# A change to a kernel

A Trainium2 kernel in Tile. Each change is traced through the code before it is run; then its result is given, and at the end why.

## The inputs

From the reference program:

~~~python
D_MODEL = 1024
BATCH = 1
SEQ = 512
DEPTH = 2
MLA_HEADS = 8
MLA_NOPE = 64
MLA_ROPE = 32
MLA_V = 64
Q_LORA = 384
KV_LORA = 256
ROPE_BASE = 10000.0
DSA_HEADS = 8
DSA_DIM = 64
IDX_HEADS = 8
IDX_DIM = 32
TOPK_MAX = 256
D_MIX = MLA_HEADS * MLA_V + DSA_HEADS * DSA_DIM
N_EXPERTS = 16
N_GROUPS = 4
EXPERTS_PER_GROUP = N_EXPERTS // N_GROUPS
TOP_K_EXPERTS = 2
GROUP_SCORE_K = 2
D_FF_EXPERT = 512
ALPHA = (2.0 * DEPTH) ** 0.25
BETA = (8.0 * DEPTH) ** -0.25
Q_BLOCK = 128
LN_EPS = 1e-5
RMS_EPS = 1e-6
SPLIT_SIZES = (Q_LORA, KV_LORA, MLA_ROPE, DSA_HEADS * DSA_DIM, DSA_DIM, DSA_DIM,
               IDX_HEADS * IDX_DIM, IDX_DIM, IDX_HEADS)
SPLIT_POINTS = tuple(int(v) for v in np.cumsum(SPLIT_SIZES)[:-1])
IN_COLS = int(sum(SPLIT_SIZES))
DSA_V_START = int(sum(SPLIT_SIZES[:5]))
kernel_name = 'hybrid_mla_dsa_grouped_moe_deepnorm'
_drawn_inputs = setup_inputs
def setup_inputs(seed: int = 0) -> dict:
    key = jax.random.key(seed)
    ks = jax.random.split(key, 20)
    f32 = jnp.float32
    nrm = lambda k, shape, s: jax.random.normal(k, shape, f32) * s
    col_scale = np.ones((IN_COLS,), np.float32)
    col_scale[DSA_V_START:DSA_V_START + DSA_DIM] = BETA
    w_in = nrm(ks[1], (DEPTH, D_MODEL, IN_COLS), D_MODEL ** -0.5) * jnp.asarray(col_scale)
    return {
        'x': jax.random.normal(ks[0], (BATCH, SEQ, D_MODEL), f32),
        'w_in': w_in,
        'q_norm_g': 1.0 + nrm(ks[2], (DEPTH, Q_LORA), 0.02),
        'w_q_up': nrm(ks[3], (DEPTH, Q_LORA, MLA_HEADS * (MLA_NOPE + MLA_ROPE)), Q_LORA ** -0.5),
        'kv_norm_g': 1.0 + nrm(ks[4], (DEPTH, KV_LORA), 0.02),
        'w_uk': nrm(ks[5], (DEPTH, KV_LORA, MLA_HEADS * MLA_NOPE), KV_LORA ** -0.5),
        'w_uv': nrm(ks[6], (DEPTH, KV_LORA, MLA_HEADS * MLA_V), BETA * KV_LORA ** -0.5),
        'w_o': nrm(ks[7], (DEPTH, D_MIX, D_MODEL), BETA * D_MIX ** -0.5),
        'ln1_g': 1.0 + nrm(ks[8], (DEPTH, D_MODEL), 0.02),
        'ln1_b': nrm(ks[9], (DEPTH, D_MODEL), 0.02),
        'router_w': nrm(ks[10], (D_MODEL, N_EXPERTS), D_MODEL ** -0.5),
        'router_bias': nrm(ks[11], (N_EXPERTS,), 0.01),
        'w_gate': nrm(ks[12], (DEPTH, N_EXPERTS, D_MODEL, D_FF_EXPERT), BETA * D_MODEL ** -0.5),
        'w_up': nrm(ks[13], (DEPTH, N_EXPERTS, D_MODEL, D_FF_EXPERT), BETA * D_MODEL ** -0.5),
        'w_down': nrm(ks[14], (DEPTH, N_EXPERTS, D_FF_EXPERT, D_MODEL), BETA * D_FF_EXPERT ** -0.5),
        'ln2_g': 1.0 + nrm(ks[15], (DEPTH, D_MODEL), 0.02),
        'ln2_b': nrm(ks[16], (DEPTH, D_MODEL), 0.02),
    }
def setup_inputs(seed=0):
    import zlib
    import numpy as np
    out = dict(_drawn_inputs(seed))
    spreads = {}
    factors = {'q_norm_g': 8.0, 'kv_norm_g': 8.0, 'router_bias': 3.895}
    for name, (base, spread) in spreads.items():
        noise = np.random.default_rng([zlib.crc32(name.encode()), seed]).standard_normal(out[name].shape)
        drawn = base * np.exp(spread * noise) if base else spread * noise
        out[name] = __import__('jax').numpy.asarray(drawn.astype(out[name].dtype))
    for name, factor in factors.items():
        out[name] = (out[name] * factor).astype(out[name].dtype)
    return out
~~~

## The kernel

This version passes the check below. Parts that the changes do not touch are left out, as marked.

~~~python
import numpy as np
from contextlib import ExitStack
import concourse.bass as bass
import concourse.tile as tile
from concourse import mybir
from concourse._compat import with_exitstack
F32 = mybir.dt.float32
BF = mybir.dt.bfloat16
F16 = mybir.dt.float16
F32R = mybir.dt.float32r
I32 = mybir.dt.int32
AF = mybir.ActivationFunctionType
OP = mybir.AluOpType
AX = mybir.AxisListType
L, T, D = 2, 512, 1024
NT = T // 128
NE, FF = 16, 512
ALPHA = (2.0 * L) ** 0.25
CAP = 128
BIG = 1e30
NU4, NX1, NU5, NBIG, NHL = 8, 4, 2, 12, 4
POOL_EVERY = 4
LOWER = 1500
LATE = NE - 2
QAT = 1
LAG = 2
AHEAD = 5
HEADS = "m0 m1d0 m2d1 m3d2 d3"
# ... lines 29 to 32 left out
N_COLT = 13
_C = {}
_off = 0
for _n, _w in (("id", 128), ("cs", 512), ("cm", 512), ("dist", 512), ("d0", 128), ("ones", 128),
               ("lt", 16), ("gw", 16), ("tok2", 4), ("slope", 8), ("rkr", 128)):
# ... lines 38 to 45 left out
def make_consts():
# ... lines 47 to 67 left out
    lt = (np.arange(4)[None, :] < np.arange(4)[:, None]).astype(np.float32)
# ... lines 69 to 74 left out
def block_kernel(ctx, tc, xT0, x0, win, wqk, wuv, wo, gvec, lnp, rw, rb, wgu, wdn, consts, stripd, rowsd, out):
    nc = tc.nc
    PS = bass.MemoryType.PSUM
    cst = ctx.enter_context(tc.tile_pool(name="cst", bufs=1))
    big = ctx.enter_context(tc.tile_pool(name="big", bufs=NBIG))
    hlp = ctx.enter_context(tc.tile_pool(name="hlp", bufs=NHL))
    sl = ctx.enter_context(tc.tile_pool(name="sl", bufs=1))
    sm = ctx.enter_context(tc.tile_pool(name="sm", bufs=2))
    psp = ctx.enter_context(tc.tile_pool(name="psp", bufs=1, space=PS))
    drm = ctx.enter_context(tc.tile_pool(name="drm", bufs=1, space=bass.MemoryType.DRAM))
    cn = cst.tile([128, NKEEP], F32, name="cn")
    strip = cst.tile([128, 512], BF, name="strip")
# ... lines 87 to 92 left out
    def C(name, a=0, b=None):
        o, w = _C[name]
        return cn[:, o + a:o + (w if b is None else b)]
    ident = C("id")
# ... lines 97 to 102 left out
        nc.sync.dma_start(rbt, bass.AP(tensor=rb.tensor, offset=rb.offset, ap=[[0, 128], [1, NE]]))
        nc.vector.tensor_scalar(rbt, rbt, 0.5, None, op0=OP.add)
    def u4(name, dt=F32):
        return sl.tile([128, 1024], dt, name=name, tag="u4", bufs=NU4)
    def x4(name, dt=F32):
        return sl.tile([128, 1024], dt, name=name, tag="x4", bufs=NX1)
    def u4p(name, dt=F32):
        t = u4(name, dt)
        return t[:, :512], t[:, 512:]
# ... lines 112 to 114 left out
    def u5(name):
        return sl.tile([128, 1280], F32, name=name, tag="u5", bufs=NU5)
    def h2(name, dt=F32):
        return sl.tile([128, 512], dt, name=name, tag="h2", bufs=2)
    def ps(tag):
        return psp.tile([128, 512], F32, name=tag, bufs={"mm": 4, "tr": 2, "pv": 2}[tag])
    def bigt(dt=F32):
        return big.tile([128, 2048], dt, name="big")
    nlo = [0]
    def split(hi, lo, src, eng=None):
        i = nc.scalar.copy(hi, src).ins
        (eng or nc.vector).tensor_sub(lo, src, hi.bitcast(F32))
        return i
    def copy_rows(out, src):
        nc.sync.dma_start(out.bitcast(F32), src.bitcast(F32))
    def granule(raw, g, eng=None):
        if eng is None:
            nlo[0] += 1
            eng = nc.gpsimd if nlo[0] % POOL_EVERY == 0 else nc.vector
        t = hlp.tile([128, 2, 1024], F32R, name="hl")
        split(t[:, 0], t[:, 1], raw[:, g * 1024:(g + 1) * 1024], eng)
        return t[:, 0], t[:, 1]
    mhalf = cst.tile([128, 8], F32, name="mhalf")
    nc.vector.memset(mhalf, -0.5)
# ... lines 139 to 188 stand in the diff
    x1d = drm.tile([T, D], F32, name="x1d")
    def mm3(p, wh, wl, xh, xl, first, last):
        n = len(wh)
        for k in range(n):
            nc.tensor.matmul(p, wh[k], xh[k], start=(first and k == 0), stop=False)
            nc.tensor.matmul(p, wh[k], xl[k], start=False, stop=False)
        for k in range(n):
            nc.tensor.matmul(p, wl[k], xh[k], start=False, stop=(last and k == n - 1))
    def load_win(l, s, wraw):
        w = bigt()
# ... lines 199 to 220 stand in the diff
            return done.pop(ct)
        def weights(ct, eng=None):
            w = granule(raw(ct // 2), ct % 2, eng or (nc.gpsimd if ct >= 3 else None))
# ... lines 224 to 233 stand in the diff
            with tc.issue_after(last_load[0]):
                nc.sync.dma_start(rkr, consts[:, NKEEP:])
        else:
            nc.sync.dma_start(rkr, consts[:, NKEEP:])
        p = proj(T_S)
        S, SR = u4p("S")
        nc.scalar.copy(S, p)
        nc.vector.tensor_mul(SR[64:128], p[64:128], C("cs")[64:128])
        ik4, ikl = u4p("ik", F32R)
        split(ik4[0:32], ikl[0:32], p[0:32])
        for j, k in ((1, ikl), (2, ik4), (3, ikl)):
            copy_rows(ik4[32 * j:32 * (j + 1)], k[0:32])
        iq = [bigt(F32R)[:, :1536].rearrange("p (h t) -> p h t", h=4) for _ in range(2)]
# ... lines 247 to 262 left out
        p = ps("mm")
# ... lines 264 to 275 left out
        for i in range(1, NT):
# ... lines 277 to 280 left out
                p = ps("mm")
# ... lines 282 to 296 left out
            src = acc
            for _ in range(16):
# ... lines 299 to 301 left out
                src = work
# ... lines 303 to 338 left out
        for i in range(4):
# ... lines 340 to 348 left out
            if i == 0:
                p = ps("pv")
                for j, q in enumerate((sqk[0], sqq[0])):
                    for t in range(NT):
                        nc.tensor.matmul(p[:, j * 4 + t:j * 4 + t + 1], q[:, t * 128:(t + 1) * 128], C("ones", 0, 1),
                                         start=True, stop=True)
# ... lines 355 to 357 left out
                rs, _ = rsqrt(ms, 8, "rms")
# ... lines 359 to 362 left out
                    p = ps("pv")
# ... lines 364 to 366 left out
                        nc.tensor.matmul(p[:, t * 128:(t + 1) * 128], C("ones"), dg, start=True, stop=True)
# ... lines 368 to 376 left out
            nc.vector.tensor_mul(c[b:b + 64], C("cs")[b:b + 64], bc[1][b:b + 64])
# ... lines 378 to 382 left out
        for t in range(NT):
            p = ps("mm")
            xs = [[ckv[k][j][:, t * 128:(t + 1) * 128] for k in range(2)] for j in range(2)]
            ws = [[w[:, 512 * k:512 * (k + 1)] for k in range(2)] for w in (wvh, wvl)]
# ... lines 387 to 395 left out
        ch, cl = ([bigt(F32R).rearrange("p (k t) -> p k t", k=8) for _ in range(2)] for _ in range(2))
# ... lines 397 to 410 left out
                p = ps("mm")
# ... lines 412 to 429 left out
        def pv(p, pt, val, s, j):
# ... lines 431 to 439 left out
                p = ps("mm")
                mm3(p, *zip(*(wq(2 * hp + s, k) for k in range(3))), *zip(*qg), True, True)
                nc.vector.tensor_mul(qs[hp][s], p, cto if s else cte)
        def latent(hp):
            p = ps("mm")
            ws = [[w[:, 512 * k + hp * 128:512 * k + (hp + 1) * 128] for k in range(2)] for w in wuk]
# ... lines 446 to 448 left out
            po = ps("pv")
# ... lines 450 to 458 left out
        def sparse(hp):
            po = ps("pv")
            for s in range(2):
# ... lines 462 to 483 left out
                pv(po, pt, lambda kb: dvt[:, kb, :], s, 4 + hp)
                yield
        queries(0)
        for order in HEADS.split():
# ... lines 488 to 491 left out
                if s == QAT and len(qs) < 4:
                    queries(len(qs))
        wos = []
        for i in range(4):
# ... lines 496 to 502 stand in the diff
                                    gv[:, l, 5 + 8 * j:13 + 8 * j][:, :, None].to_broadcast([128, 8, NE]), op=OP.mult)
        p = ps("pv")
        for k in range(8):
            nc.tensor.matmul(p[:, :2 * NE], C("ones"), wgb[:, k], start=(k == 0), stop=(k == 7))
        c01 = sm.tile([128, 2 * NE], F32, name="c01", bufs=1)
        nc.scalar.copy(c01, p[:, :2 * NE])
        R = route_tiles()
        lg = sm.tile([128, NT * NE], F32, name="lg", bufs=1)
        zs = [u4("z") for _ in range(NT)]
        for t in range(2):
            nc.sync.dma_start(zs[t], x_dram[t * 128:(t + 1) * 128, :])
        pre = {("gu", 0): load_gu(l, 0), ("gu", 1): [], ("gu", 2): [], "x1": []}
        gr, pp = {}, {}
        def mix(t, k, ii=(0, 1)):
            if k == 0:
                pp[t] = [ps("mm"), ps("mm")]
            if t % 2 == 0:
                gr[t // 2, k] = granule(wos[k // 2], k % 2)
            wh, wl = gr[t // 2, k]
# ... lines 522 to 547 stand in the diff
                t, k = 2 * ((s - LAG) // 8) + 1, (s - LAG) % 8
                mix(t, k)
                if t == 1 and k == 7:
                    half(1, 0)
                    half(1, 1)
                    norm(1)
                    nc.sync.dma_start(zs[3], x_dram[3 * 128:, :])
                    pre["gu", 1] = load_gu(l, 1)
                    pre["xg"] = xg_tile(), xg_tile()
                    route(R, lg, 0, 2)
# ... lines 558 to 560 left out
                half(t, 0)
                half(t, 1)
                norm(t)
            if t == 0 and k == 7:
# ... lines 565 to 570 stand in the diff
            half(3, i)
        norm(3)
        route(R, lg, 2, 4)
        return R, pre
    def xg_tile():
        t = u5("xg")[:, :D]
        with tc.issue_after(last_mask[0].ins):
            nc.gpsimd.memset(t, 0.0)
        return t
    def load_gu(l, e, part=None, after=None):
        ws = []
        for k in range(4) if part is None else (part,):
            w = bigt()
            i = nc.sync.dma_start(w, wgu[l, e, :, 2048 * k:2048 * (k + 1)]).ins
            if after is not None:
                tc.add_manual_dep(i, after.name, mybir.DependencyInfo(mybir.DependencyClass.Sync,
                                                                      mybir.DependencyReason.DATA),
                                  reason="small transfers first")
            ws.append(w)
        return ws if part is None else ws[0]
    def load_wd(l, e):
        ws = []
# ... lines 593 to 597 left out
    def route_tiles():
        W = NT * NE
        R = {n: sm.tile([128, W], F32, name="r_" + n, bufs=1) for n in ("pos", "a2", "gm")}
        R["sel"] = sm.tile([128, W], BF, name="r_sel", bufs=1)
        R["gates"] = sm.tile([128, 2 * NT], F32, name="r_gates", bufs=1)
        R["cmi"] = sm.tile([128, 1], I32, name="r_cmi", bufs=1)
        R["rv"] = sm.tile([128, NT * NE], F16, name="r_rv", bufs=1)
# ... lines 605 to 608 left out
    def route(R, lg, ta, tb):
        n = tb - ta
        W = n * NE
        cs = slice(ta * NE, tb * NE)
        def st(m=W):
            t = R["scr"][:, R["o"]:R["o"] + m]
            R["o"] += m
# ... lines 616 to 619 left out
            return t.rearrange("p (g a b) -> p g a b", a=4, b=4)
        def v16(t):
            return t.rearrange("p (g a) -> p g a", a=16)
        G = 4 * n
# ... lines 624 to 630 stand in the diff
        pr = st(G * 6).rearrange("p (g j) -> p g j", j=6)
        nc.vector.tensor_add(pr[:, :, 0:3], b4[:, :, 0:3], b4[:, :, 1:4])
        nc.vector.tensor_add(pr[:, :, 3:5], b4[:, :, 0:2], b4[:, :, 2:4])
        nc.vector.tensor_add(pr[:, :, 5:6], b4[:, :, 0:1], b4[:, :, 3:4])
        gs = st(G)
        nc.vector.reduce_max(gs, pr, axis=AX.X)
        gs4 = gs.rearrange("p (t g) -> p t g", t=n)
        mx = st(n)
        nc.vector.reduce_max(mx, gs4, axis=AX.X)
        ge = st(G)
        ge4 = ge.rearrange("p (t g) -> p t g", t=n)
        nc.vector.tensor_tensor(ge4, gs4, mx[:, :, None].to_broadcast([128, n, 4]), op=OP.is_equal)
        nc.vector.tensor_mul(ge, ge, C("gw", 0, G))
        nc.vector.reduce_max(mx, ge4, axis=AX.X)
        nc.vector.tensor_tensor(ge4, ge4, mx[:, :, None].to_broadcast([128, n, 4]), op=OP.is_equal)
        t1, t2 = st(4 * W), st(4 * W)
        lt = C("lt")[:, None, :].to_broadcast([128, G, 16])
# ... lines 648 to 651 left out
        nc.vector.tensor_mul(v16(t1), v16(t1), lt)
        nc.vector.tensor_max(t1, t1, t2)
        rk = st()
        nc.vector.reduce_sum(rk, t1.rearrange("p (a b) -> p a b", b=4), axis=AX.X)
        nc.vector.scalar_tensor_tensor(sel.rearrange("p (g j) -> p g j", j=4), rk.rearrange("p (g j) -> p g j", j=4),
                                       1.5, ge[:, :, None].to_broadcast([128, G, 4]), op0=OP.is_lt, op1=OP.mult)
        pc = ps("pv")
# ... lines 659 to 666 stand in the diff
        W = NT * NE
        sel, gm, a2 = R["sel"], R["gm"], R["a2"]
        scr = u4("route2")
        t1, ws = scr[:, :4 * W], scr[:, 4 * W:4 * W + NT]
        def tok(t):
            return t.rearrange("p (t e) -> p t e", t=NT)
        lt = C("lt")[:, None, :].to_broadcast([128, 16, 16])
        s4 = sel.rearrange("p (g j) -> p g j", j=4)
        nc.vector.tensor_tensor(t1.rearrange("p (g a b) -> p g a b", a=4, b=4),
                                s4[:, :, None, :].to_broadcast([128, 16, 4, 4]),
                                s4[:, :, :, None].to_broadcast([128, 16, 4, 4]), op=OP.mult)
        t16 = t1.rearrange("p (g a) -> p g a", a=16)
        nc.vector.tensor_mul(t16, t16, lt)
        nc.vector.reduce_sum(a2, t1.rearrange("p (a b) -> p a b", b=4), axis=AX.X)
        nc.vector.tensor_add(R["rv"], rv[:, 1], a2)
# ... lines 682 to 688 stand in the diff
        nc.vector.tensor_scalar(gm, gm, 0.5, 0.5, op0=OP.mult, op1=OP.add)
        nc.vector.tensor_mul(gm, gm, sel)
        nc.vector.reduce_sum(ws, tok(gm), axis=AX.X)
        nc.vector.reciprocal(ws, ws)
        nc.vector.scalar_tensor_tensor(tok(gm), tok(gm), 0.5 / ALPHA, ws[:, :, None].to_broadcast([128, NT, NE]),
                                       op0=OP.mult, op1=OP.mult)
        t2 = scr[:, 5 * W:6 * W]
        nc.vector.tensor_mul(t1[:, :W], gm, a2)
        nc.vector.reduce_sum(R["gates"][:, NT:], tok(t1[:, :W]), axis=AX.X)
        nc.vector.tensor_sub(t2, gm, t1[:, :W])
        nc.vector.reduce_sum(R["gates"][:, :NT], tok(t2), axis=AX.X)
    def silu_mul(h, pg, pu):
        nc.scalar.activation(h, pg, AF.Tanh, scale=0.5)
        nc.vector.scalar_tensor_tensor(h, h, 1.0, pg, op0=OP.add, op1=OP.mult)
        nc.vector.tensor_mul(h, h, pu)
    def ffn_plain(l, e, xg):
# ... lines 705 to 708 left out
        xt = u4p("xt")
        for i in range(2):
            nc.scalar.copy(xt[i], transpose4(xg, 512 * i))
        pg, pu = ps("mm"), ps("mm")
# ... lines 713 to 720 left out
        py = [ps("pv"), ps("pv")]
# ... lines 722 to 728 left out
    def experts(l, r, pre):
        scat = []
        st = {}
        def fetch(e):
            oh = sm.tile([128, NT, 128], F16, name="oh")
            pos = r["pos"].rearrange("p (t e) -> p t e", t=NT)[:, :, e:e + 1]
            nc.vector.tensor_tensor(oh, slot[:, None, :].to_broadcast([128, NT, 128]),
                                    pos.to_broadcast([128, NT, 128]), op=OP.is_equal)
            ii = sm.tile([128, 2], I32, name="ii", bufs=6)
            xg = pre["xg"][e % 2]
            st[e] = dict(xg=xg, ii=ii, oh=oh)
            index(e, 0)
            return nc.gpsimd.indirect_dma_start(out=xg, out_offset=None, in_=xdr[l],
                                                in_offset=bass.IndirectOffsetOnAxis(ap=ii[:, 0:1], axis=0),
                                                bounds_check=T - 1, oob_is_err=False).ins
        def index(e, j):
# ... lines 745 to 751 stand in the diff
            if i == 0:
                st[e]["x"] = u4("xh", F32R), u4("xl", F32R)
            xh, xl = st[e]["x"]
            p = transpose4(st[e]["xg"], 512 * i)
            st[e]["c"] = split(xh[:, i * 512:(i + 1) * 512], xl[:, i * 512:(i + 1) * 512], p)
        def gate_up(e, between):
            xh, xl = st[e]["x"]
            pg, pu = ps("mm"), ps("mm")
            for k in range(8):
# ... lines 761 to 768 stand in the diff
                    nc.tensor.matmul(pg, x, w[:, :512], start=(k == 0 and x is a and w is wh), stop=last)
                    nc.tensor.matmul(pu, x, w[:, 512:], start=(k == 0 and x is a and w is wh), stop=last)
            h = h2("h")
            silu_mul(h, pg, pu)
            st[e]["h"] = h
        def h_T(e):
            p = transpose4(st[e]["h"], 0)
# ... lines 776 to 785 stand in the diff
                    for i in range(2):
# ... lines 787 to 800 stand in the diff
            scatter(e, y)
        def scatter(e, y):
            s = nc.gpsimd.indirect_dma_start(out=ydr[l], in_=y, in_offset=None,
                                             out_offset=bass.IndirectOffsetOnAxis(ap=st[e]["ii"][:, 1:2], axis=0),
                                             bounds_check=2 * T - 1, oob_is_err=False)
            for o in scat:
                tc.declare_no_dep(s.ins, o.ins, reason="rows of other tokens")
            scat.append(s)
        def late_rows(e):
            ohT, of = r["ohT"][:, (e - LATE) * 512:(e - LATE + 1) * 512], h2("of")
            nc.gpsimd.tensor_copy(of, st[e]["oh"].rearrange("p a b -> p (a b)"))
            nc.scalar.copy(ohT, transpose4(of, 0))
            p = ps("pv")
            for t in range(NT):
                nc.tensor.matmul(p[:, 0:1], of[:, t * 128:(t + 1) * 128], r["gm"][:, t * NE + e:t * NE + e + 1],
                                 start=(t == 0), stop=(t == NT - 1))
            gs = sm.tile([128, 1], F32, name="gs")
            nc.vector.tensor_copy(gs, p[:, 0:1])
# ... lines 819 to 833 stand in the diff
                between[2] = lambda: h_T(e - 1)
            if e + 1 < NE:
                between[5] = lambda: rows_T(e + 1, 0)
                between[6] = lambda: rows_T(e + 1, 1)
            if e == LATE - 1:
                r["ohT"] = u4("ohT", F32R)
            if LATE - 1 <= e < NE - 1:
                between[3] = lambda: late_rows(e + 1)
            if e == 0:
                between[0] = lambda: (fetch(2), index(2, 1))
            if e + 3 < NE:
# ... lines 845 to 858 stand in the diff
        od = drm.tile([NE, 128, NT], F32, name=f"od{l}")
        with tc.If(cnt > CAP):
            W = NT * NE
            scr = u4("oscr")
            ov, de = scr[:, :W], scr[:, W:2 * W]
            om = scr[:, 2 * W:3 * W].rearrange("p (e m) -> p e m", e=NE)
            nc.vector.tensor_scalar(ov, r["pos"], float(CAP) + 0.5, None, op0=OP.is_gt)
            d3 = de.rearrange("p (t e) -> p t e", t=NT)
            nc.vector.tensor_add(d3, r["a2"].rearrange("p (t e) -> p t e", t=NT),
                                 C("tok2")[:, :, None].to_broadcast([128, NT, NE]))
            nc.vector.tensor_scalar(de, de, -4096.0, None, op0=OP.add)
            nc.vector.tensor_mul(de, de, ov)
            nc.vector.tensor_scalar(de, de, 4096.0, None, op0=OP.add)
            nc.vector.tensor_copy(om, de.rearrange("p (t e) -> p e t", t=NT))
            nc.sync.dma_start(od.rearrange("e p m -> p e m"), om)
            with tc.For_i(0, NE, 1) as e:
                oe = sm.tile([128, NT], F32, name="o_oe", bufs=1)
                nc.sync.dma_start(oe, od[bass.ds(e, 1)].rearrange("o p m -> p (o m)"))
                oi = sm.tile([128, NT], I32, name="o_oi", bufs=1)
                nc.vector.tensor_copy(oi, oe)
                for t in range(NT):
                    xr = u4("xr")
                    nc.sync.dma_start(xr, xdr[l][t * 128:(t + 1) * 128, :])
                    ffn_plain(l, e, xr)
# ... lines 883 to 949 stand in the diff
        d = i // 2, (slice(None), slice(i % 2 * 1024, (i % 2 + 1) * 1024))
        nc.sync.dma_start(xf[d[0]][d[1]], xT0[:, c])
        nc.sync.dma_start(w0[d[0]][d[1]], win[0, :, c])
        split(xh[d[0]][d[1]], xl[d[0]][d[1]], xf[d[0]][d[1]], nc.gpsimd if i % 2 else nc.vector)
# ... lines 954 to 964 stand in the diff
    x = a["x"].reshape(T, D)
    w = a["w_in"]
    qa, kva, kr, dq, dk, dv, iq, ik, iw = np.split(w, np.cumsum([384, 256, 32, 512, 64, 64, 256, 32]), axis=2)
    sw = np.concatenate([kr[:, :, 16:], kr[:, :, :16]], axis=2)
    pad = np.zeros((L, D, 24), w.dtype)
    cols = np.concatenate([ik, iw, pad, kr, sw, iq, dk, dv, kva, qa, dq], axis=2)
    win = c(cols.reshape(L, 8, 128, N_COLT, 128).transpose(0, 2, 3, 1, 4)).reshape(L, 128, N_COLT * 1024)
    q = a["w_q_up"].reshape(L, 384, 8, 96)
    heads = []
    for h in range(8):
        nope, rope = q[:, :, h, :64], q[:, :, h, 64:]
        swap = np.concatenate([rope[..., 16:], rope[..., :16]], axis=2)
        heads.append(np.concatenate([rope, swap, nope] if h % 2 else [nope, rope, swap], axis=2))
# ... lines 978 to 982 left out
    lnp = np.stack([a["ln1_g"], a["ln1_b"], a["ln2_g"], a["ln2_b"]], axis=1)
    gu = np.concatenate([a["w_gate"].reshape(L, NE, 8, 128, FF), a["w_up"].reshape(L, NE, 8, 128, FF)], axis=4)
# ... lines 985 to 1001 left out
def kernel(**inputs):
# ... lines 1003 to 1006 left out
    args = [nc.dram_tensor(n, v.shape, mybir.dt.from_np(v.dtype), kind="ExternalInput").ap()
            for n, v in arrays.items()]
    args.append(nc.dram_tensor("out_0_dram", (1, T, D), F32, kind="ExternalOutput").ap()
# ... lines 1010 to 1014 left out
~~~

## The check

Each version is built for the chip and then run in the instruction-level simulator with its race detector on. The run must end, and the outputs must be finite and agree with the reference within bounds. A version can fail by a data race, a semaphore race, a deadlock, NaN or inf, wrong values, a read of memory that it has not written, or a refusal by the build. The simulator fills memory that was never written with NaN and refuses most reads of bytes that still belong to an earlier tile. Tile gives a tile its slot at its first write; tiles of one tag take their slots in the order in which the code first writes them, while other ready work may be reordered; a deadlock over slots is found when the kernel is built.

## Change 1, to the kernel above

~~~diff
--- before.py
+++ after.py
@@ -139,50 +139,24 @@
     def rsqrt(v, n, tag):
         y = sm.tile([128, n], F32, name=tag + "y")
         return y, nc.gpsimd.tensor_tensor(y, v, mhalf[:, :n], op=OP.pow).ins
-    def layer_norm(z, s0, s1, g, b, out, between):
-        nm = sm.tile([128, 1], F32, name="lnm")
-        nc.vector.tensor_scalar(nm, s0, s1, -1.0 / D, op0=OP.add, op1=OP.mult)
-        q = sm.tile([128, 1], F32, name="lnq")
-        jk = u4("jk")
-        nc.scalar.activation(jk, z, AF.Square, bias=nm, accum_out=q)
-        nc.vector.scalar_tensor_tensor(out, z, nm, g, op0=OP.add, op1=OP.mult)
-        v = sm.tile([128, 1], F32, name="lnv")
-        i = nc.vector.tensor_scalar(v, q, 1.0 / D, 1e-5, op0=OP.mult, op1=OP.add).ins
-        r, ri = rsqrt(v, 1, "ln")
-        with tc.issue_after(i):
-            i = between(nm, r)
-        with tc.issue_after(i):
-            nc.vector.scalar_tensor_tensor(out, out, r, b, op0=OP.mult, op1=OP.add)
-        return ri
     def transpose4(src, c0):
         p = ps("tr")
         for k in range(4):
-            nc.tensor.transpose(p[:, k * 128:(k + 1) * 128], src[:, c0 + k * 128:c0 + (k + 1) * 128], ident)
+            last_T[0] = nc.tensor.transpose(p[:, k * 128:(k + 1) * 128], src[:, c0 + k * 128:c0 + (k + 1) * 128],
+                                            ident).ins
         return p
+    last_T = [None]
+    def warm(n, tile, after):
+        with tc.issue_after(after):
+            for _ in range(n):
+                after = nc.tensor.matmul(tile, strip[:, :128], strip, start=True, stop=True).ins
+        return after
     last_load, last_mask = [None], [None]
-    def ln_params(l, i):
-        r = []
+    def ln_param(l, k, r):
         with tc.issue_after(last_load[0]):
-            for k in (2 * i, 2 * i + 1):
-                t = u4("lnp")
-                a = lnp[l, k]
-                nc.sync.dma_start(t, bass.AP(tensor=a.tensor, offset=a.offset, ap=[[0, 128], [1, D]]))
-                r.append(t)
-        return r
-    def ln_rows(l):
-        lnr = bigt()[0:1].rearrange("p (a b) -> p a b", a=2)
-        with tc.issue_after(last_load[0]):
-            for k in range(2):
-                nc.sync.dma_start(lnr[:, k], lnp[l, 2 + k:3 + k, :])
-        r = []
-        for k in range(2):
-            t = u4("lnp")
-            for i in range(2):
-                p = ps("mm")
-                nc.tensor.matmul(p, C("ones")[0:1], lnr[:, k, i * 512:(i + 1) * 512], start=True, stop=True)
-                nc.scalar.copy(t[:, i * 512:(i + 1) * 512], p)
+            t, a = u4("lnp"), lnp[l, k]
+            last_load[0] = nc.sync.dma_start(t, bass.AP(tensor=a.tensor, offset=a.offset, ap=[[0, 128], [1, D]])).ins
             r.append(t)
-        return r
     xdr = [drm.tile([T, D], F32, name=f"xdr{l}") for l in range(L)]
     ydr = [drm.tile([2 * T, D], F32, name=f"ydr{l}") for l in range(L)]
     iqd = drm.tile([2, 2, 128, 384], F32, name="iqd")
@@ -199,22 +173,26 @@
         n = min(2, N_COLT - 2 * s) * 1024
         last_load[0] = nc.sync.dma_start(w[:, :n], win[l, :, 2 * s * 1024:2 * s * 1024 + n]).ins
         wraw[s] = w
-    def attention(l, xh, xl, wraw, x_dram):
+    def attention(l, xh, xl, wraw, first, rest, x_dram):
         xh, xl = ([t.rearrange("p (k t) -> p k t", k=4) for t in x] for x in (xh, xl))
         def raw(s):
-            if s not in wraw:
-                load_win(l, s, wraw)
+            for i in range(s + 1):
+                if i not in wraw:
+                    load_win(l, i, wraw)
             return wraw[s]
         done = {}
         def proj(ct):
             if l and ct == 0:
-                ws = []
+                raw((3 + AHEAD) // 2)
                 for c in range(4):
-                    ws.append(weights(c, nc.vector if c == 1 else nc.gpsimd))
                     done[c] = ps("mm")
                 for a in range(2):
-                    for c in range(4):
-                        project(done[c], ws[c], slice(256 * a, 256 * (a + 1)))
+                    if a:
+                        rest()
+                    for c in (0, 2):
+                        for j in range(3):
+                            for d in (c, c + 1):
+                                project(done[d], first[d], slice(256 * a, 256 * (a + 1)), (j,))
             if ct not in done:
                 done[ct] = ps("mm")
                 project(done[ct], weights(ct), slice(0, T))
@@ -224,10 +202,12 @@
             if ct + AHEAD < N_COLT:
                 raw((ct + AHEAD) // 2)
             return w
-        def project(p, w, ts):
-            wh, wl = ([t[:, k * 128:(k + 1) * 128] for k in range(8)] for t in w)
-            mm3(p[:, ts], wh, wl, [xh[k // 4][:, k % 4, ts] for k in range(8)],
-                [xl[k // 4][:, k % 4, ts] for k in range(8)], True, True)
+        def project(p, w, ts, jj=(0, 1, 2)):
+            for j in jj:
+                for k in range(8):
+                    x = (xl if j == 2 else xh)[k // 4][:, k % 4, ts]
+                    nc.tensor.matmul(p[:, ts], w[j == 1][:, k * 128:(k + 1) * 128], x, start=(j + k == 0),
+                                     stop=(j == 2 and k == 7))
         ke, ko = x4p("ke")
         rkr = u4("rkr")[:, :NCONST - NKEEP]
         if l:
@@ -496,7 +476,10 @@
             w = bigt()
             last_load[0] = nc.sync.dma_start(w, wo[l, i]).ins
             wos.append(w)
-        g, b = ln_params(l, 0)
+        ln = []
+        for k in range(2):
+            ln_param(l, k, ln)
+        g, b = ln
         wgb = sm.tile([128, 8, 2, NE], F32, name="wgb", bufs=1)
         for j in range(2):
             nc.gpsimd.tensor_tensor(wgb[:, :, j, :], rwt,
@@ -522,26 +505,46 @@
             xa, xb = (x[t // 2][:, k, t % 2 * 128:(t % 2 + 1) * 128] for x in (ch, cl))
             for x, w, first, last in ((xa, wh, k == 0, False), (xa, wl, False, False), (xb, wh, False, k == 7)):
                 for i in ii:
-                    nc.tensor.matmul(pp[t][i], x, w[:, i * 512:(i + 1) * 512], start=first, stop=last)
+                    R["pe"] = nc.tensor.matmul(pp[t][i], x, w[:, i * 512:(i + 1) * 512], start=first, stop=last).ins
         xts, pls, sums = {}, {}, {}
         def half(t, i):
             if i == 0:
-                xts[t], pls[t], sums[t] = u4p("xt"), ps("pv"), sm.tile([128, 2], F32, name="lns")
+                xts[t], pls[t], sums[t] = u4p("xt"), ps("pv"), sm.tile([128, 2, 6], F32, name="lns")
             zi = zs[t][:, i * 512:(i + 1) * 512]
-            nc.vector.scalar_tensor_tensor(zi, zi, ALPHA, pp[t][i], op0=OP.mult, op1=OP.add,
-                                           accum_out=sums[t][:, i:i + 1])
-            nc.scalar.copy(xts[t][i], transpose4(zs[t], 512 * i))
+            nc.vector.scalar_tensor_tensor(zi, zi, ALPHA, pp[t][i], op0=OP.mult, op1=OP.add)
+            nc.vector.bn_stats(sums[t][:, i], zi)
+            end = t == NT - 1 and i == 1
+            if end:
+                warm(6, R["warm"], R["pe"])
+            p = transpose4(zs[t], 512 * i)
+            nc.scalar.copy(xts[t][i], p)
+            if end:
+                warm(4, R["warm"], last_T[0])
             for k in range(4 * i, 4 * i + 4):
-                nc.tensor.matmul(pls[t][:, :NE], xts[t][i][:, (k % 4) * 128:(k % 4 + 1) * 128], wgb[:, k, 0, :],
-                                 start=(k == 0), stop=(k == 7))
+                R["pe"] = nc.tensor.matmul(pls[t][:, :NE], xts[t][i][:, (k % 4) * 128:(k % 4 + 1) * 128],
+                                           wgb[:, k, 0, :], start=(k == 0), stop=(k == 7)).ins
+            if end:
+                warm(14, R["warm"], R["pe"])
         def norm(t):
-            ss, lt = sums[t], lg[:, t * NE:(t + 1) * NE]
+            z, lt = zs[t], lg[:, t * NE:(t + 1) * NE]
             x1 = x4("x1")
             pre["x1"].append(x1)
-            def logits(nm, rs):
-                nc.vector.scalar_tensor_tensor(lt, c01[:, :NE], nm, pls[t][:, :NE], op0=OP.mult, op1=OP.add)
-                return nc.vector.scalar_tensor_tensor(lt, lt, rs, c01[:, NE:], op0=OP.mult, op1=OP.add).ins
-            R["rs"] = layer_norm(zs[t], ss[:, 0:1], ss[:, 1:2], g, b, x1, logits)
+            mv = sm.tile([128, 2], F32, name="lnm")
+            nc.vector.bn_aggr(mv, sums[t].rearrange("p a b -> p (a b)"))
+            m = mv[:, 0:1]
+            v = sm.tile([128, 1], F32, name="lnv")
+            i = nc.vector.tensor_scalar(v, mv[:, 1:2], 1e-5, None, op0=OP.add).ins
+            rs, R["rs", t] = rsqrt(v, 1, "ln")
+            with tc.issue_after(i):
+                nc.vector.scalar_tensor_tensor(x1, z, m, g, op0=OP.subtract, op1=OP.mult)
+                nc.vector.scalar_tensor_tensor(lt, c01[:, :NE], m, pls[t][:, :NE], op0=OP.mult, op1=OP.subtract)
+                i = nc.vector.scalar_tensor_tensor(lt, lt, rs, c01[:, NE:], op0=OP.mult, op1=OP.subtract).ins
+            with tc.issue_after(R["rs", t] if t == NT - 1 else i):
+                if t < NT - 1:
+                    nc.vector.scalar_tensor_tensor(x1, x1, rs, b, op0=OP.mult, op1=OP.add)
+                else:
+                    nc.scalar.activation(x1, x1, AF.Copy, scale=rs)
+                    R["x1"] = nc.gpsimd.tensor_add(x1, x1, b).ins
             (nc.sync if t == NT - 1 else nc.scalar).dma_start(xdr[l][t * 128:(t + 1) * 128, :], x1)
         for s in range(16):
             if s >= LAG:
@@ -565,6 +568,7 @@
                 nc.sync.dma_start(zs[2], x_dram[2 * 128:3 * 128, :])
         pre["wd", 0] = load_wd(l, 0)
         pre["gu", 2] = [load_gu(l, 2, j) for j in range(2)]
+        R["warm"] = ps("mm")
         for i in range(2):
             for k in range(8 - LAG, 8):
                 mix(3, k, (i,))
@@ -624,7 +628,7 @@
         gm = R["gm"][:, cs]
         sel = R["sel"][:, cs]
         bia = st()
-        nc.scalar.activation(gm, lg[:, cs], AF.Tanh, scale=0.5)
+        nc.scalar.activation(gm, lg[:, cs], AF.Tanh, scale=-0.5)
         nc.vector.scalar_tensor_tensor(tok(bia), tok(gm), 0.5, rbt[:, None, :].to_broadcast([128, n, NE]),
                                        op0=OP.mult, op1=OP.add)
         b4 = bia.rearrange("p (g j) -> p g j", j=4)
@@ -659,8 +663,10 @@
         for t in range(ta, tb):
             o = (t - ta) * NE
             for u in range(t + 1):
-                nc.tensor.matmul(pc[:, o:o + NE], strip[:, 128:256] if u < t else strip[:, 0:128],
-                                 R["sel"][:, u * NE:(u + 1) * NE], start=(u == 0), stop=(u == t))
+                R["pe"] = nc.tensor.matmul(pc[:, o:o + NE], strip[:, 128:256] if u < t else strip[:, 0:128],
+                                           R["sel"][:, u * NE:(u + 1) * NE], start=(u == 0), stop=(u == t)).ins
+        if tb == NT:
+            warm(4, R["warm"], R["pe"])
         nc.vector.tensor_mul(R["pos"][:, cs], pc[:, :W], sel)
         R["t1"] = t1
     def route_rest(R):
@@ -682,7 +688,7 @@
         cmx = scr[:, 4 * W + NT:4 * W + NT + 1]
         nc.vector.reduce_max(cmx, R["pos"], axis=AX.X)
         pm = ps("tr")
-        nc.tensor.transpose(pm[0:1, 0:128], cmx, ident)
+        warm(4, R["warm"], nc.tensor.transpose(pm[0:1, 0:128], cmx, ident).ins)
         cm1 = scr[:, 4 * W + NT + 1:4 * W + NT + 2]
         nc.vector.reduce_max(cm1[0:1], pm[0:1, 0:128], axis=AX.X)
         nc.vector.tensor_copy(R["cmi"][0:1], cm1[0:1])
@@ -745,7 +751,8 @@
             p = ps("pv")
             for t in range(NT):
                 m = (r["rv"] if j else rv[:, 0])[:, t * NE + e:t * NE + e + 1]
-                nc.tensor.matmul(p[:, 0:1], st[e]["oh"][:, t, :], m, start=(t == 0), stop=(t == NT - 1))
+                st[e]["pe"] = nc.tensor.matmul(p[:, 0:1], st[e]["oh"][:, t, :], m, start=(t == 0),
+                                               stop=(t == NT - 1)).ins
             st[e]["i"] = nc.vector.tensor_scalar(st[e]["ii"][:, j:j + 1], p[:, 0:1], (512.0, 1024.0)[j], None,
                                                  op0=OP.add).ins
         def rows_T(e, i):
@@ -761,8 +768,8 @@
                 if k in between:
                     between[k]()
                 with ExitStack() as stack:
-                    if e == 0 and k < 2:
-                        stack.enter_context(tc.issue_after(r["rs"]))
+                    if e == 0:
+                        stack.enter_context(tc.issue_after((r["rs", 2], r["x1"])[k] if k < 2 else st[1]["i"]))
                     wh, wl = granule(pre["gu", e][k // 2], k % 2, nc.gpsimd if e == 0 and k < 2 else nc.vector if e == 0 else None)
                 a, b = xh[:, k * 128:(k + 1) * 128], xl[:, k * 128:(k + 1) * 128]
                 for x, w, last in ((a, wh, False), (b, wh, False), (a, wl, k == 7)):
@@ -776,10 +783,12 @@
             hh, hl = u4p("hT", F32R)
             r["anchor"] = split(hh, hl, p)
             st[e]["hT"] = (hh, hl)
-        def down(e):
+        def down(e, between=None):
             hh, hl = st[e]["hT"]
-            py = [ps("pv"), ps("pv")]
+            py = [ps("mm" if e == NE - 1 else "pv") for _ in range(2)]
             for k in range(4):
+                if k == 2 and between is not None:
+                    between()
                 wh, wl = granule(pre["wd", e][k // 2], k % 2)
                 a, b = hh[:, k * 128:(k + 1) * 128], hl[:, k * 128:(k + 1) * 128]
                 for x, w, last in ((a, wh, False), (b, wh, False), (a, wl, k == 3)):
@@ -787,14 +796,21 @@
                         nc.tensor.matmul(py[i], x, w[:, i * 512:(i + 1) * 512],
                                          start=(k == 0 and x is a and w is wh), stop=last)
             if e >= LATE:
-                y = hlp.tile([128, 2, 1024], F32R, name="hl")
+                y = bigt(F32R).rearrange("p (a b) -> p a b", a=2)
                 gs = st[e]["gs"]
-                for i in range(2):
-                    yh, yl = (y[:, j, i * 512:(i + 1) * 512] for j in range(2))
-                    nc.scalar.activation(yh, py[i], AF.Copy, scale=gs)
-                    nc.vector.scalar_tensor_tensor(yl, py[i], gs, yh.bitcast(F32), op0=OP.mult, op1=OP.subtract)
+                def parts():
+                    if e < NE - 1:
+                        yf = u4("yf")
+                        for i in range(2):
+                            nc.scalar.activation(yf[:, i * 512:(i + 1) * 512], py[i], AF.Copy, scale=gs)
+                        split(y[:, 0], y[:, 1], yf, nc.gpsimd)
+                        return
+                    for i in range(2):
+                        yh, yl = (y[:, j, i * 512:(i + 1) * 512] for j in range(2))
+                        nc.scalar.activation(yh, py[i], AF.Copy, scale=gs)
+                        nc.vector.scalar_tensor_tensor(yl, py[i], gs, yh.bitcast(F32), op0=OP.mult, op1=OP.subtract)
                 r["y"].append(y)
-                return
+                return parts() if e < NE - 1 else parts
             y = u4("y")
             for i in range(2):
                 nc.scalar.copy(y[:, i * 512:(i + 1) * 512], py[i])
@@ -819,15 +835,17 @@
             st[e]["gs"] = gs
         g0 = fetch(0)
         fetch(1)
+        warm(3, r["warm"], st[1]["pe"])
         with tc.issue_after(st[1]["i"]):
             route_rest(r)
         index(0, 1)
         index(1, 1)
-        overflow(l, r)
+        warm(8, r["warm"], st[1]["pe"])
+        with tc.manual_schedule(engines={mybir.EngineType.SP}):
+            overflow(l, r)
+            pre["gu", 2] += [load_gu(l, 2, j) for j in (2, 3)]
         rows_T(0, 0)
         rows_T(0, 1)
-        with tc.issue_after(st[0]["c"]):
-            pre["gu", 2] += [load_gu(l, 2, j) for j in (2, 3)]
         for e in range(NE):
             between = {}
             if e:
@@ -845,14 +863,21 @@
                 between[7] = lambda: (fetch(e + 3), index(e + 3, 1))
             gate_up(e, between)
             if e:
-                down(e - 1)
+                down(e - 1, (lambda: h_T(e)) if e == NE - 1 else None)
             if e + 1 < NE and ("wd", e + 1) not in pre:
                 pre["wd", e + 1] = load_wd(l, e + 1)
             if e + 3 < NE:
                 pre["gu", e + 3] = load_gu(l, e + 3)
-        h_T(NE - 1)
-        down(NE - 1)
-        return ln_rows(l)
+        y_parts = down(NE - 1)
+        r["ys"], pre["win"], ln = [], {}, []
+        ln_param(l, 2, ln)
+        for t in range(NT):
+            r["ys"].append(load_y(l, t))
+            if t == 1:
+                ln_param(l, 3, ln)
+            if l + 1 < L and t % 2:
+                load_win(l + 1, t // 2, pre["win"])
+        return y_parts, *ln
     def overflow(l, r):
         cnt = nc.values_load(r["cmi"][0:1, 0:1], min_val=0, max_val=T,
                              skip_runtime_bounds_check_because="a count of at most T tokens")
@@ -883,67 +908,139 @@
                     nc.gpsimd.indirect_dma_start(out=ydr[l],
                                                  out_offset=bass.IndirectOffsetOnAxis(ap=oi[:, t:t + 1], axis=0),
                                                  in_=xr, in_offset=None, bounds_check=2 * T - 1, oob_is_err=False)
-    def combine(l, r, g, b, xs, wraw):
+    def load_y(l, t):
+        y = bigt()
+        with tc.issue_after(last_load[0]):
+            last_load[0] = nc.sync.dma_start(y, ydr[l][2 * t * 128:2 * (t + 1) * 128, :].rearrange("(p a) d -> p (a d)", a=2)).ins
+        return y
+    def add_y(r, xs, t, aa=(0, 1)):
+        i = None
+        for a in aa:
+            y, ga = r["ys"][t][:, a * D:(a + 1) * D], r["gates"][:, a * NT + t:a * NT + t + 1]
+            if t < 2:
+                i = nc.vector.scalar_tensor_tensor(xs[t], y, ga, xs[t], op0=OP.mult, op1=OP.add).ins
+            else:
+                nc.scalar.activation(y, y, AF.Copy, scale=ga)
+                i = nc.gpsimd.tensor_add(xs[t], xs[t], y).ins
+        return i
+    def combine(l, r, y_parts, g, b, xs, win):
         last = l == L - 1
         xh, xl = ((None if last else [bigt(F32R), bigt(F32R)]) for _ in range(2))
-        ga = r["gates"]
-        ys = []
-        for t in range(NT):
-            y = bigt()
-            nc.sync.dma_start(y, ydr[l][2 * t * 128:2 * (t + 1) * 128, :].rearrange("(p a) d -> p (a d)", a=2))
-            ys.append(y)
-        if not last:
-            load_win(l + 1, 0, wraw)
-            load_win(l + 1, 1, wraw)
-        for t in range(NT):
-            z, y0, y1 = xs[t], ys[t][:, :D], ys[t][:, D:]
-            for a, y in enumerate((y0, y1)):
-                ga_t = ga[:, a * NT + t:a * NT + t + 1]
-                if t < 2:
-                    nc.vector.scalar_tensor_tensor(z, y, ga_t, z, op0=OP.mult, op1=OP.add)
-                else:
-                    nc.scalar.activation(y, y, AF.Copy, scale=ga_t)
-                    nc.gpsimd.tensor_add(z, z, y)
-        prev = None
-        for t0 in range(0, NT, 2):
-            with ExitStack() as stack:
-                if prev is not None:
-                    stack.enter_context(tc.issue_after(prev))
-                ss = sm.tile([128, 2, 2], F32, name="cs")
-                for u in range(2):
-                    t = t0 + u
-                    for i in range(2):
-                        p = ps("pv")
-                        for e, y in enumerate(r["y"]):
-                            for j in range(2):
-                                nc.tensor.matmul(p, r["ohT"][:, e * 512 + t * 128:e * 512 + (t + 1) * 128],
-                                                 y[:, j, i * 512:(i + 1) * 512], start=(e + j == 0), stop=(e + j == 2))
-                        zi = xs[t][:, i * 512:(i + 1) * 512]
-                        nc.vector.scalar_tensor_tensor(zi, p, 1.0, zi, op0=OP.mult, op1=OP.add,
-                                                       accum_out=ss[:, i, u:u + 1])
-                nm = sm.tile([128, 2], F32, name="cnm")
-                nc.vector.tensor_add(nm, ss[:, 0], ss[:, 1])
-                nc.vector.tensor_scalar(nm, nm, -1.0 / D, None, op0=OP.mult)
-                q = sm.tile([128, 2], F32, name="cq")
-                for u in range(2):
-                    z = xs[t0 + u]
-                    nc.scalar.activation(ys[t0 + u][:, :D], z, AF.Square, bias=nm[:, u:u + 1], accum_out=q[:, u:u + 1])
-                    nc.vector.scalar_tensor_tensor(z, z, nm[:, u:u + 1], g, op0=OP.add, op1=OP.mult)
-                v = sm.tile([128, 2], F32, name="cv")
-                nc.vector.tensor_scalar(v, q, 1.0 / D, 1e-5 / ALPHA ** 2, op0=OP.mult, op1=OP.add)
-                rs, prev = rsqrt(v, 2, "cl")
-            for u in range(2):
-                t = t0 + u
-                z = xs[t]
-                nc.vector.scalar_tensor_tensor(z, z, rs[:, u:u + 1], b, op0=OP.mult, op1=OP.add)
-                if last:
-                    nc.scalar.dma_start(out[t * 128:(t + 1) * 128, :], z)
-                    continue
-                nc.scalar.dma_start(x1d[t * 128:(t + 1) * 128, :], z)
+        ys, pz, nm, va, rs, xt, ws = r["ys"], {}, {}, {}, {}, {}, {}
+        def join(t, e):
+            for i in range(2):
+                if e == 0:
+                    pz[t, i] = ps("pv" if t in (1, 2) else "mm")
+                for j in range(2):
+                    nc.tensor.matmul(pz[t, i], r["ohT"][:, e * 512 + t * 128:e * 512 + (t + 1) * 128],
+                                     r["y"][e][:, j, i * 512:(i + 1) * 512], start=(e + j == 0), stop=(e + j == 2))
+        def mean(t):
+            ss = sm.tile([128, 2], F32, name="cs")
+            for i in range(2):
+                zi = xs[t][:, i * 512:(i + 1) * 512]
+                nc.vector.scalar_tensor_tensor(zi, pz[t, i], 1.0, zi, op0=OP.mult, op1=OP.add, accum_out=ss[:, i:i + 1])
+            nm[t] = sm.tile([128, 1], F32, name="cnm")
+            nc.vector.tensor_scalar(nm[t], ss[:, 0:1], ss[:, 1:2], -1.0 / D, op0=OP.add, op1=OP.mult)
+            va[t] = sm.tile([128, 1], F32, name="cq")
+            nc.scalar.activation(ys[t][:, :D], xs[t], AF.Square, bias=nm[t], accum_out=va[t])
+        def var(t):
+            v = sm.tile([128, 1], F32, name="cv")
+            nc.vector.tensor_scalar(v, va[t], 1.0 / D, 1e-5 / ALPHA ** 2, op0=OP.mult, op1=OP.add)
+            rs[t], _ = rsqrt(v, 1, "cl")
+        def scale(t):
+            nc.vector.scalar_tensor_tensor(xs[t], xs[t], nm[t], g, op0=OP.add, op1=OP.mult)
+        def finish(t, i):
+            c = slice(i * 512, (i + 1) * 512)
+            z = xs[t][:, c]
+            nc.vector.scalar_tensor_tensor(z, z, rs[t], b[:, c], op0=OP.mult, op1=OP.add)
+            if i and last:
+                store(t)
+        def store(t):
+            nc.scalar.dma_start((out if last else x1d)[t * 128:(t + 1) * 128, :], xs[t])
+        def parts(t, i):
+            if not last:
+                xt[t, i] = transpose4(xs[t], 512 * i).rearrange("p (a b) -> p a b", a=4)
+                nc.scalar.copy(cols(xh, t, i), xt[t, i])
+        def cols(x, t, i):
+            return x[i].rearrange("p (k t) -> p k t", k=4)[:, :, t * 128:(t + 1) * 128]
+        def small(t, i):
+            if not last:
+                nc.vector.tensor_sub(cols(xl, t, i), xt[t, i], cols(xh, t, i).bitcast(F32))
+        def copy_w(c):
+            if not last:
+                t = hlp.tile([128, 2, 1024], F32R, name="hl")
+                src = win[c // 2][:, c % 2 * 1024:(c % 2 + 1) * 1024]
+                nc.scalar.copy(t[:, 0], src)
+                ws[c] = t[:, 0], t[:, 1], src
+        def sub_w(c, eng=nc.vector):
+            if not last:
+                hi, lo, src = ws[c]
+                eng.tensor_sub(lo, src, hi.bitcast(F32))
+        def split_w(c, eng):
+            copy_w(c)
+            sub_w(c, eng)
+        E = mybir.EngineType
+        with tc.manual_schedule(engines={E.DVE, E.Pool, E.Activation, E.PE}):
+            add_y(r, xs, 0)
+            add_y(r, xs, 1)
+            y_parts()
+            for e in range(2):
+                for t in range(2):
+                    join(t, e)
+            copy_w(0)
+            sub_w(0, nc.gpsimd)
+            mean(0)
+            mean(1)
+            var(0)
+            scale(0)
+            var(1)
+            add_y(r, xs, 2, (0,))
+            copy_w(1)
+            finish(0, 0)
+            finish(0, 1)
+            add_y(r, xs, 2, (1,))
+            scale(1)
+            parts(0, 0)
+            parts(0, 1)
+            finish(1, 0)
+            finish(1, 1)
+            for e in range(2):
+                join(2, e)
+            add_y(r, xs, 3)
+            small(0, 0)
+            small(0, 1)
+            copy_w(2)
+            parts(1, 0)
+            parts(1, 1)
+            for e in range(2):
+                join(3, e)
+            sub_w(1)
+            small(1, 0)
+            small(1, 1)
+            copy_w(3)
+            mean(2)
+            sub_w(2, nc.gpsimd)
+            sub_w(3, nc.gpsimd)
+            mean(3)
+            if not last:
+                store(0)
+                store(1)
+            var(2)
+            scale(2)
+            var(3)
+            finish(2, 0)
+            finish(2, 1)
+            scale(3)
+            finish(3, 0)
+            finish(3, 1)
+        def rest():
+            for u in range(2, 4):
                 for i in range(2):
-                    p = transpose4(z, 512 * i).rearrange("p (a b) -> p a b", a=4)
-                    split(*(x[i].rearrange("p (k t) -> p k t", k=4)[:, :, t * 128:(t + 1) * 128] for x in (xh, xl)), p)
-        return xh, xl
+                    parts(u, i)
+                for i in range(2):
+                    small(u, i)
+                store(u)
+        return xh, xl, rest, [ws[c] for c in range(4)] if ws else None
     xf, xh, xl, w0 = ([bigt(dt), bigt(dt)] for dt in (F32, F32R, F32R, F32))
     for i in range(4):
         c = slice(i * 1024, (i + 1) * 1024)
@@ -954,11 +1051,12 @@
     load_consts()
     src = x0
     wraw = {0: w0[0], 1: w0[1]}
+    rest = ws = None
     for l in range(L):
-        r, pre = attention(l, xh, xl, wraw, src)
-        g, b = experts(l, r, pre)
-        wraw = {}
-        xh, xl = combine(l, r, g, b, pre["x1"], wraw)
+        r, pre = attention(l, xh, xl, wraw, ws, rest, src)
+        y = experts(l, r, pre)
+        wraw = pre["win"]
+        xh, xl, rest, ws = combine(l, r, *y, pre["x1"], wraw)
         src = x1d
 def layouts(a):
     c = np.ascontiguousarray
~~~

### Trace

1. Hunks in order.
- `layer_norm` and `ln_rows` go; `warm`, `last_T`, `ln_param` come. The `u4` tile `jk` and one `big` tile (`lnr`) disappear.
- `attention` takes `first, rest`; `raw` loads all earlier pieces; `proj(0)` of layer 1 interleaves pairs of `mm` banks; `project` takes a list of passes.
- `half`/`norm`: `bn_stats` into `lns` [128,2,6], `bn_aggr` into `lnm` [128,2], logits negated, `warm` matmuls into an `mm` tile.
- `route`: scale -0.5; `warm` there and in `route_rest`.
- `index` keeps `st[e]["pe"]`; `gate_up` has other anchors; `down` has a hook, `mm` banks for the last expert, and late `y` tiles in `big`.
- `experts`: `overflow` and two loads under `manual_schedule` on SP; y, norm and `win` loads at the end.
- `combine`: rewritten per token block, with a manual order on four engines and a deferred `rest`.

2. The sign of the logits. Formerly lt = c0·(-m) + pls, then lt·rs + c1. Now `op0=OP.mult, op1=OP.subtract` gives c0·m - pls, and `lt, rs, c01[:, NE:]` with subtract gives -(rs·(pls - c0·m) + c1), the exact negative. `AF.Tanh, scale=-0.5` restores tanh(logit/2), and `gm*0.5+0.5` later is unchanged. Closed by the -0.5.

3. Statistics. Each `bn_stats` reads 512 fp32 values of `zi`, after the write with `ALPHA`, and fills `sums[t][:, i]`, 6 values. `bn_aggr` takes all 12 and gives mean and variance. Since the old `q/D + 1e-5` was also the population variance, `mv[:,1:2] + 1e-5` matches. `x1 = (z - m)*g`, then `*rs + b`. For t = 3 the scaling is an ACTIVATE with `scale=rs` and the addition of `b` is on GpSimd; both operands are in SBUF. `lns` grows from 8 to 48 bytes in two slots while `lnq` goes, so the growth is negligible.

4. Is the warm tile ever read, or does it take a bank for ever? `R["warm"] = ps("mm")` is first written in `half(3,1)`. The `mm` tag has 4 slots: `pp[3]` holds two, the warm tile one, and `pp[2]` has been consumed by `half(2,*)`. Its last write is `warm(8, ...)` in `experts`, before `gate_up(0)` asks for `pg, pu`. Nothing reads it; all its writers are on TensorE, where the Trainium skill's PSUM page says matmuls complete in program order. Operands `strip[:, :128]` and `strip` are bf16 and give 128x512 fp32, one bank. Each anchor (`R["pe"]`, `last_T[0]`, `st[1]["pe"]`) is assigned before its use: `fetch(1)` calls `index(1,0)`, which sets `"pe"`.

5. Anchors in `gate_up`: for e = 0, k = 0 takes `r["rs", 2]`, k = 1 takes `r["x1"]`, both GpSimd instructions matching the GpSimd subtract; k from 2 takes `st[1]["i"]`, VectorE, matching. All are traced earlier, so no backward edge exists.

6. Loads under SP order. Before them `big` holds gu0 (4), gu1 (4), wd0 (2) and two parts of gu2: 12 of 12. Parts 2 and 3 wait for gu0 pieces to be read by the granules of `gate_up(0)`. Do those need a later SP transfer? They need gu0, already loaded, and the gathered rows, whose last store to `xdr` on sync is traced before. No cycle. The body of `ffn_plain` is partly left out; its place relative to these slots is as before.

7. `down` at the end. For e = 15 in the loop, `down(14, h_T(15))` runs the hook at k = 2; `st[15]["h"]` exists, since `gate_up(15)` precedes. The `tr` tile and an `hT` slot suffice: `u4` then holds about ohT, hT14, hT15, y13 and yf, under 8, and the rest drain without needing later work. `down(15)` uses two `mm` banks; pg and pu of expert 15 hold the other two until `silu_mul`. It returns `parts` uncalled, and `y_parts()` in `combine` fills `y[:,0]` and `y[:,1]` before `join(t, 1)` reads them.

8. `big` through the layer change. First writes: y14, ys0, ys1, win0, ys2, ys3, win1, y15, xh0, xh1, xl0, xl1. That is 12, and 12 is `NBIG`. Earlier gu15 and wd15 are freed by `gate_up(15)` and `down(15)`, which need none of these. Next come pieces 2, 3 and 4 from `raw(4)`; they wait for y14, y15 or ys, last read in `join(3,*)`, `mean` and `add_y`, all traced earlier. It fits, without a cycle.

9. `combine`, PSUM. pz0 in `mm`, pz1 in `pv`; pz2 in `pv` after `mean(1)`; pz3 in `mm`, where py of expert 15 was consumed by `y_parts` and pz0 by `mean(0)`. Start is at e+j = 0, stop at e+j = 2; every open group has a bank of its own, so no start flag clears another's bits. `tr` has 2 slots: `parts(0,0)`, `parts(0,1)`; then `parts(1,*)` on PE waits for `small(0,*)`, which stands earlier in VectorE's order, behind only `finish(1,*)`. No cross wait.

10. `combine`, small tiles with 2 slots. `cnm` of t = 2 needs `nm[0]` free: `scale(0)` is earlier. `cly` of t = 2 needs `finish(0,*)`; of t = 3, `finish(1,*)`; both earlier. `cq` of t = 2 needs `var(0)`. Does the Square junk `ys[t][:, :D]` overwrite y unread? For t = 2 both `add_y` parts precede `mean(2)`, for t = 3 likewise; closed.

11. Weights for layer 1. `copy_w(0..3)` reads `win[0]` and `win[1]`, loaded at t = 1 and t = 3. The four `hl` tiles fill `hlp` and stay until both halves of `proj(0)` are done; the next granule is `weights(4)`, later. With c in (0, 2) and d in (c, c+1), each bank gets passes j = 0, 1, 2; `w[j == 1]` picks the low weights only for j = 1, and `xl` only for j = 2: hi·hi, lo·hi, hi·lo, as before. Start at j + k = 0.

12. A start for half a = 1 in a bank holding the finished half a = 0: the PSUM page says bits are cleared, not data, and the first half accumulates no more. Columns 0:256 keep their sums.

13. Who writes `xh`, `xl` columns 256:512 before half a = 1? `rest()` runs `parts(u,i)` and `small(u,i)` for u = 2, 3 just before those projections, and stores rows 256 onward to `x1d`; rows 0 to 255 are stored in `combine`. In the last layer `parts` is skipped and `finish` stores each block to `out`. `ke` in `x4` is written after `proj` returns, with `xs[0]` free.

14. Weighing. The riskiest new access is `big` through the layer change, with `xl[1]` the twelfth of the tiles that step 8 counts; it is closed by the frees in step 8. The other is the halved projection, closed by `rest()` before a = 1. What remains is builder behaviour of `manual_schedule` around a conditional, which no printed line decides. No fault was found; the forecast is a pass.

Verdict before the run: it passes the check (chance of passing: 80 in 100).

### Result

The version passed the check.

## Why change 1 passed

A near version was refused by the build:

~~~text
ValueError: I-2499: Engine Pool is invalid for TensorScalarPtr instruction. Must be DVE. A scalar_tensor_tensor runs only on the Vector engine (DVE), and the compiler refuses the program. Use nc.vector.scalar_tensor_tensor
  line 1092, in kernel: block_kernel(tc, *args)
  line 1038, in block_kernel: r, pre = attention(l, xh, xl, wraw, ws, src)
  line 577, in attention: norm(3)
  line 547, in norm: R["x1"] = (nc.gpsimd if t == NT - 1 else nc.vector).scalar_tensor_tensor(
~~~

From that version to this one (the hunks that bear on the fault; 16 others are left out):

~~~diff
--- before.py
+++ after.py
@@ -545,6 +541,9 @@
                 i = nc.vector.scalar_tensor_tensor(lt, lt, rs, c01[:, NE:], op0=OP.mult, op1=OP.subtract).ins
             with tc.issue_after(R["rs", t] if t == NT - 1 else i):
-                R["x1"] = (nc.gpsimd if t == NT - 1 else nc.vector).scalar_tensor_tensor(
-                    x1, x1, rs, b, op0=OP.mult, op1=OP.add).ins
+                if t < NT - 1:
+                    nc.vector.scalar_tensor_tensor(x1, x1, rs, b, op0=OP.mult, op1=OP.add)
+                else:
+                    nc.scalar.activation(x1, x1, AF.Copy, scale=rs)
+                    R["x1"] = nc.gpsimd.tensor_add(x1, x1, b).ins
             (nc.sync if t == NT - 1 else nc.scalar).dma_start(xdr[l][t * 128:(t + 1) * 128, :], x1)
         for s in range(16):
@@ -921,5 +931,5 @@
             for i in range(2):
                 if e == 0:
-                    pz[t, i] = ps("pv" if t % 2 else "mm")
+                    pz[t, i] = ps("pv" if t in (1, 2) else "mm")
                 for j in range(2):
                     nc.tensor.matmul(pz[t, i], r["ohT"][:, e * 512 + t * 128:e * 512 + (t + 1) * 128],
@@ -957,8 +969,8 @@
         def copy_w(c):
             if not last:
-                hi = hlp.tile([128, 1024], F32R, name="hl")
+                t = hlp.tile([128, 2, 1024], F32R, name="hl")
                 src = win[c // 2][:, c % 2 * 1024:(c % 2 + 1) * 1024]
-                nc.scalar.copy(hi, src)
-                ws[c] = hi, src.bitcast(F32R), src
+                nc.scalar.copy(t[:, 0], src)
+                ws[c] = t[:, 0], t[:, 1], src
         def sub_w(c, eng=nc.vector):
             if not last:
~~~

The place where it could most easily have broken is the last block's normalisation, where the addition of `b` moves to GpSimd; the weighted sum of expert outputs for t of 2 and 3 was on GpSimd before the change. The near version put a fused multiply-add there: `R["x1"] = (nc.gpsimd if t == NT - 1 else nc.vector).scalar_tensor_tensor(`. The build refused it: "A scalar_tensor_tensor runs only on the Vector engine (DVE)". That rule comes from the message.

The passing version splits the operation. For t = 3, `nc.scalar.activation(x1, x1, AF.Copy, scale=rs)` multiplies on ScalarE, and `nc.gpsimd.tensor_add(x1, x1, b)` adds on GpSimd, both on SBUF tiles. `add_y` does the same for t of 2 and 3, and `scale` stays on `nc.vector`. The build of the near version stopped at `norm(3)`, so the message says nothing of the lines traced after it.

The rest holds by order: `rest()` fills columns 256 to 511 of `xh` and `xl` before the a = 1 projections, and the negated logits are undone by `scale=-0.5`. The twelve `big` tiles that step 8 counts fit in `NBIG` of 12.

On a chip. No chip run of this version is shown, and a pass in the simulator leaves that open.

The trace in hindsight. The forecast was right. Steps 3 and 13 decided most: step 3 put the addition of `b` on GpSimd with both operands in SBUF, without naming the fused form that would be refused, and step 13 closed the late half of `xh` and `xl`.

The count in step 6 stands: gu0 (4), gu1 (4), wd0 (2) and two parts of gu2 make 12 live tiles, and the other `big` tiles of `attention` have had their last reads traced by then. Step 6 rested on left-out lines for `load_wd` and `ffn_plain`, and step 14 left `manual_schedule` around a conditional open; the pass settles that the build accepts it and that no slot deadlock arises.

To carry over. When elementwise work moves to GpSimd, check that the exact instruction form exists there: here a `scalar_tensor_tensor` became a ScalarE scaling plus a GpSimd `tensor_add`.
